# Two layers of gated FFNs around a sparse-attention mixer, then normalisation

A Trainium2 kernel in Tile, and a series of changes to it. Each change is traced through the code, then its result is given.

The kernel runs two layers of FFN, attention mixer and FFN over 256 rows, keeping x resident in SBUF, and ends with an RMS norm in `finish`. `loader` brings weights into "raw" tiles, and `splitter` splits those wrapped in a `Unit` into high and low F32R halves (`whi`, `wlo`, six slots each), which `prod` and `prod_t` multiply as three matmuls into PSUM banks. `Norm.turn` transposes x on TensorE and writes scaled `xhi` and `xlo`, while the row factor `rs` is applied after the products. Python generators under `Flow` model engine times at build and fix the order in which instructions are issued; `fl.get` and `fl.put` count slots, and `Event` marks when data is ready. The framework derives the semaphores from the tiles' reads and writes, and a tile gets its slot at its first write.

## The inputs

The reference program's inputs, by name, type and shape:

~~~text
x: float32 [1, 256, 1024]
ffa_norm: float32 [2, 1024]
ffa_w_gate: float32 [2, 1024, 2816]
ffa_w_up: float32 [2, 1024, 2816]
ffa_w_down: float32 [2, 2816, 1024]
mix_norm: float32 [2, 1024]
w_in: float32 [2, 1024, 2840]
cmp_pos_k: float32 [2, 32, 64]
cmp_k_w1: float32 [2, 2048, 256]
cmp_k_w2: float32 [2, 256, 64]
cmp_pos_v: float32 [2, 32, 64]
cmp_v_w1: float32 [2, 2048, 256]
cmp_v_w2: float32 [2, 256, 64]
moba_out_norm: float32 [2, 512]
nsa_out_norm: float32 [2, 512]
w_out: float32 [2, 1024, 1024]
ffb_norm: float32 [2, 1024]
ffb_w_gate: float32 [2, 1024, 2816]
ffb_w_up: float32 [2, 1024, 2816]
ffb_w_down: float32 [2, 2816, 1024]
final_norm: float32 [1024]
~~~

## The kernel

This version passes the check below. Parts that the changes do not touch are left out, as marked.

~~~python
from contextlib import ExitStack
import concourse.bass as bass
import concourse.tile as tile
from concourse import mybir
from concourse._compat import with_exitstack
from concourse.masks import make_identity
F32 = mybir.dt.float32
F32R = mybir.dt.float32r
I32 = mybir.dt.int32
BF16 = mybir.dt.bfloat16
AF = mybir.ActivationFunctionType
OP = mybir.AluOpType
AX = mybir.AxisListType
T = 2
D = 1024
KT = D // 128
FF = 2816
IN = 2840
HD = 64
NH = 8
EPS = 1e-6
BIG = 1e30
TH = 0.2
SEQ = "A Q B D v k M E F n m".split()
PROJ = {"A": (2048, 512), "Q": (1536, 512), "B": (2560, 280), "D": (0, 512), "E": (512, 512), "F": (1024, 512)}
SLOPES = [2.0 ** -(h + 1) for h in range(NH)]
GELU_C, GELU_K = 0.7978845608028654, 0.044715
TAIL = 2
NSA = "1 0".split()
MOBA = "0 1".split()
RB = 0
RA = 1
BAL = 0.4
TH0 = 2.0
COLD = 5.0
WARM = 8
ARRIVE = [4.4, 5.2, 6.7, 7.4], [8.9, 9.6, 11.1, 11.8]
ARRIVE_X = [3.5, 5.9, 8.1, 10.3]
HOP = 0.3
PLANS = ("g0 u0 g2 11 u2 51 21 31 g4 61 71 13 u4 41 53 23 33 h5 63 73 43".split(),) + (
    "g0 u0 11 g2 51 21 31 u2 61 71 13 g4 41 53 23 33 u4 63 73 h5 43".split(),) * 3
AC = 0.1
DV = 0.06
class Event:
    def __init__(self):
        self.t = None
    def set(self, t):
        self.t = t
class Flow:
    def __init__(self):
        self.clock = 1.4
        self.eng = {"act": 2.9, "dve": 1.0}
        self.pools = {}
        self.threads = []
        self.count = 0
    def pool(self, tag, items):
        self.pools[tag] = [(0.0, i) for i in items]
    def get(self, tag):
        return ("get", tag)
    def put(self, tag, item=0, at=None):
        self.pools[tag].append((self.clock if at is None else at, item))
    def pe(self, c):
        self.clock += c if self.clock > COLD else 2 * c
        return self.clock + HOP
    def on(self, e, c, after=0.0):
        self.eng[e] = max(self.eng[e], self.clock, after) + c
        return self.eng[e] + HOP
    def dve(self, n, after=0.0):
        return self.on("dve", DV + n * 0.00104, after)
    def act(self, n, more=0.0):
        return self.on("act", AC + n * 0.00083 + more)
    def spawn(self, gen, rank=0):
        self.count += 1
        self.threads.append([rank, self.count, gen, self.clock])
    def due(self, req):
        if isinstance(req, Event):
            return req.t
        if isinstance(req, tuple):
            p = self.pools[req[1]]
            return min(t for t, _ in p) if p else None
        return req
    def step(self, th):
        req, val = th[3], None
        if isinstance(req, tuple):
            p = self.pools[req[1]]
            i = min(range(len(p)), key=lambda j: p[j][0])
            val = p.pop(i)[1]
        try:
            r = th[2].send(val)
            th[3] = self.clock if r is None else r
        except StopIteration:
            self.threads.remove(th)
# ... lines 93 to 106 left out
def hybrid_kernel(ctx, tc, x_in, ffa_norm, ffa_w_gate, ffa_w_up, ffa_w_down, mix_norm, w_in,
# ... lines 108 to 111 left out
    PS = bass.MemoryType.PSUM
    consts = ctx.enter_context(tc.tile_pool(name="consts", bufs=1))
    big = ctx.enter_context(tc.tile_pool(name="big", bufs=1))
    wts = ctx.enter_context(tc.tile_pool(name="wts", bufs=4))
    work = ctx.enter_context(tc.tile_pool(name="work", bufs=7))
    mid = ctx.enter_context(tc.tile_pool(name="mid", bufs=8))
    small = ctx.enter_context(tc.tile_pool(name="small", bufs=3))
    psum = ctx.enter_context(tc.tile_pool(name="psum", bufs=4, space=PS))
    ctx.enter_context(tc.manual_schedule())
    fl = Flow()
    NRAW, NW, NP = 5, 6, 5
# ... lines 123 to 125 left out
    def bank(tag, bufs):
        return psum.tile([128, 512], F32, name=tag, tag=tag, bufs=bufs)
    def tbank():
        return bank("tb", 2)
    def wk(shape, name):
        return work.tile(shape, F32, name=name, tag="work")
    def md(shape, name, bufs):
        return mid.tile(shape, F32, name=name, tag=name, bufs=bufs)
    x = consts.tile([128, T, D], F32, name="x")
    gall = consts.tile([128, 64], F32, name="gall")
    ident = consts.tile([128, 128], F32, name="ident")
    ones = consts.tile([128, 128], F32, name="ones")
    def raw_tile():
        return wts.tile([128, 2048], F32, name="raw", tag="raw", bufs=NRAW)
    class Raw:
        def __init__(self, src, a, b, loads=1):
            self.src, self.a, self.b, self.loads = src, a, b, loads
            self.landed = [Event() for _ in range(4)]
            raws.append(self)
        def rows(self, i, n):
            m = self.a * self.b // 4
            return self.tile[:, i * m:(i + n) * m]
    class Sum:
        def __init__(self, raw, src, before):
            self.raw, self.src, self.before = raw, src, before
            self.a, self.b, self.rows = raw.a, raw.b, raw.rows
            self.landed = [Event() for _ in range(4)]
            sums_.append(self)
    class Unit:
        def __init__(self, raw, done=True, fine=False, grouped=False):
            self.raw, self.a, self.b = raw, raw.a, raw.b
            self.done, self.grouped = done, grouped
            self.step = 1 if fine or grouped else 2
            self.ready, self.halves = [Event() for _ in range(4)], []
            self.over = Event()
            units_.append(self)
        def part(self, i):
            k = self.a // 2
            return [z[:, i % k * self.b:(i % k + 1) * self.b] for z in self.halves[i // k]]
        def when(self, i):
            return self.ready[4 * (i + 1) // self.a - 1]
    raws, units_, sums_ = [], [], []
    def order(src, a, b, loads=1, **k):
        return Unit(Raw(src, a, b, loads), fine=loads > 1, **k)
    def split(raw, hi, lo, n):
        nc.scalar.activation(hi, raw, AF.Copy)
        t = fl.act(n)
        nc.vector.tensor_tensor(lo, raw, hi.bitcast(F32), OP.subtract)
        return max(t, fl.dve(n))
    def loader():
        for j, u in enumerate(raws):
            yield fl.get("raw")
            n = u.a * u.b
            u.tile = raw_tile()
            dst = u.tile[:, :n].rearrange("p (a b) -> p a b", a=u.a)
            if isinstance(u.src, list):
                o = 0
                for s in u.src:
                    w = s.shape[-1]
                    nc.sync.dma_start(dst[:, :, o:o + w], s)
                    o += w
            else:
                for i in range(u.loads):
                    k = u.a // u.loads
                    if j == 0 and i == 2:
                        load_x(1)
                    if j == 1 and i % 2 == 0:
# ... lines 193 to 202 left out
    def adder():
        for z in sums_:
            yield z.before.over
            r = z.raw
            nc.gpsimd.dma_start(r.tile[:, :r.a * r.b].rearrange("p (a b) -> p a b", a=r.a), z.src, accum_op=OP.add)
            loader.last = max(fl.clock + 2.0, loader.last) + 3.1
            for e in z.landed:
                e.set(loader.last + 2.0)
    def splitter():
        def view(u, z, i, turned=False):
            m = u.a * u.b // 4
            z = z[:, i % 2 * m:(i % 2 + u.step) * m]
            if not u.grouped:
                return z
            return z.rearrange("p (r g d) -> p g r d" if turned else "p (g r d) -> p g r d", r=4, g=2)
        def source(u, i):
            src = u.raw.rows(i, u.step)
            return src.rearrange("p (g r d) -> p g r d", g=2, r=4) if u.grouped else src
        def low(u, i, t):
            hi, lo = u.halves[i // 2]
            nc.vector.tensor_tensor(view(u, lo, i, True), source(u, i), view(u, hi.bitcast(F32), i, True), OP.subtract)
            e = fl.dve(u.step * u.a * u.b // 4, after=t)
            for j in range(i, i + u.step):
                u.ready[j].set(e)
            if i + u.step == 4:
                u.over.set(e)
                if u.done:
                    fl.put("raw", 0, e)
        last = None
        for u in units_:
            for i in range(0, 4, u.step):
# ... lines 234 to 238 left out
                if i % 2 == 0:
                    yield fl.get("w")
                    u.halves.append(tuple(wts.tile([128, 1024], F32R, name=z, tag=z, bufs=NW) for z in ("whi", "wlo")))
# ... lines 242 to 245 left out
    def copy(dst, src, n):
        if fl.eng["act"] + 0.1 < fl.eng["dve"]:
            nc.scalar.activation(dst, src, AF.Copy)
            return fl.act(n)
        nc.vector.tensor_copy(dst, src)
        return fl.dve(n)
    def free_w(u=None):
        fl.put("w", 0)
    def cols(w, c0, n, kh):
        return w[kh * 512:(kh + 1) * 512, c0:c0 + n].rearrange("(k p) n -> p k n", p=128)
    def prod3(ps, xh, xl, wh, wl, first, last):
        nc.tensor.matmul(ps, xh, wh, start=first, stop=False, skip_group_check=True)
        nc.tensor.matmul(ps, xh, wl, start=False, stop=False, skip_group_check=True)
        nc.tensor.matmul(ps, xl, wh, start=False, stop=last, skip_group_check=True)
        fl.pe(3 * (0.0133 + wh.shape[-1] / 2400))
    def prod(ps, xs, t, k, u, i, sl, first, last):
        xh, xl = (z[:, k, t * 128:(t + 1) * 128] for z in xs)
        wh, wl = (z[:, sl] for z in u.part(i))
        prod3(ps, xh, xl, wh, wl, first, last)
    def prod_t(ps, j, xs, k, u, i, c, first, last):
        ps = ps[:, j * 256:(j + 1) * 256]
        wh, wl = (z[:, c * 128:(c + 1) * 128] for z in u.part(i))
        nc.tensor.matmul(ps, wh, xs[0][:, k], start=first and j == 0, stop=False, skip_group_check=True)
        nc.tensor.matmul(ps, wh, xs[1][:, k], start=False, stop=False, skip_group_check=True)
        nc.tensor.matmul(ps, wl, xs[0][:, k], start=False, stop=last, skip_group_check=True)
        fl.pe(3 * 0.12)
    def newton(parts, n, y):
        w = y.shape[-1]
        v = small.tile([128, w], F32, name="v", tag="v")
        u = small.tile([128, w], F32, name="u", tag="u")
        nc.vector.tensor_scalar(v, parts[0], 0.5 / n, 0.5 * EPS, op0=OP.mult, op1=OP.add)
        for p in parts[1:]:
            nc.vector.scalar_tensor_tensor(v, p, 0.5 / n, v, op0=OP.mult, op1=OP.add)
        nc.vector.tensor_scalar(y.bitcast(I32), v.bitcast(I32), -0.5,
                                float(0x5f3759df - (1 << 22) - (1 << 31)), op0=OP.mult, op1=OP.add)
        for _ in range(3):
            if w == 1:
                nc.vector.scalar_tensor_tensor(u, y, v, y, op0=OP.mult, op1=OP.mult)
            else:
                nc.vector.tensor_tensor(u, y, y, OP.mult)
                nc.vector.tensor_tensor(u, u, v, OP.mult)
            nc.vector.scalar_tensor_tensor(y, u, 1.5, y, op0=OP.subtract, op1=OP.mult)
        return fl.on("dve", 1.9 if w == 1 else 2.2)
    def spread(dst, r, e):
        w = r.shape[-1]
        yield e
        yield fl.get("work")
        d = wk([128, 512], "diag")
        for i in range(w):
            nc.vector.tensor_scalar(d[:, i * 128:(i + 1) * 128], ident, r[:, i:i + 1], None, op0=OP.mult)
        yield fl.dve(w * 128, 0.1)
        yield fl.get("tb")
        ps = tbank()
        nc.tensor.matmul(ps[:, :w * 128], ones, d[:, :w * 128], start=True, stop=True)
        yield fl.pe(0.215 * w)
        fl.put("work")
        e = copy(dst, ps[:, :w * 128], w * 128)
        fl.put("tb", 0, e)
        return e
    class Norm:
        def __init__(self, gi, wide=False):
            self.gi, self.wide = gi, wide
            self.xs = (big.tile([128, KT, 256], F32R, name="xhi", tag="xhi"),
                       big.tile([128, KT, 256], F32R, name="xlo", tag="xlo"))
            self.rs = small.tile([128, T], F32, name="rs", tag="rs", bufs=4)
            self.ss = small.tile([128, 2, T], F32, name="ss2", tag="ss2")
            if wide:
                self.rsb = mid.tile([128, 256], F32, name="rsb", tag="rsb", bufs=1)
            self.turned = {(k, t): Event() for k in range(KT) for t in range(T)}
            self.scaled, self.spread = Event(), Event()
            self.count = 0
        def gain(self, k):
            return gall[:, self.gi + k:self.gi + k + 1]
        def turn(self, ks, ts, e=0.0):
            yield e
            yield fl.get("tb")
            ps = tbank()
            n = 128 * len(ts)
            for i, k in enumerate(ks):
                for t in ts:
                    nc.tensor.transpose(ps[:, i * n + (t - ts[0]) * 128:i * n + (t - ts[0] + 1) * 128],
                                        x[:, t, k * 128:(k + 1) * 128], ident)
            yield fl.pe(0.44)
            sl = slice(ts[0] * 128, ts[0] * 128 + n)
            es = []
            for i, k in enumerate(ks):
                nc.scalar.activation(self.xs[0][:, k, sl], ps[:, i * n:(i + 1) * n], AF.Copy, scale=self.gain(k))
                es.append(fl.act(n))
            for i, k in enumerate(ks):
                nc.vector.scalar_tensor_tensor(self.xs[1][:, k, sl], ps[:, i * n:(i + 1) * n], self.gain(k),
                                               self.xs[0][:, k, sl].bitcast(F32), op0=OP.mult, op1=OP.subtract)
                e = fl.dve(n, es[i])
                for t in ts:
                    self.turned[k, t].set(e)
            fl.put("tb", 0, e)
        def squares(self, t, c, e=0.0):
            yield e
            self.count += 1
            last = self.count == 2 * T
            yield fl.get("work")
            junk = wk([128, 512], "junk")
            nc.scalar.activation(junk, x[:, t, c * 512:(c + 1) * 512], AF.Square, accum_out=self.ss[:, c, t:t + 1])
            e = fl.act(512, 0.2)
            fl.put("work", 0, e)
            if last:
                yield e
                e = newton([self.ss[:, 0], self.ss[:, 1]], D, self.rs)
                self.scaled.set(e)
                if self.wide:
                    self.spread.set((yield from spread(self.rsb, self.rs, e)))
        def pair(self, t, c):
            yield from self.turn(range(4 * c, 4 * c + 4), (t,))
            fl.spawn(self.squares(t, c))
    def ffn_units(wg, wu, wd, plan, first):
        us = {}
        chain = {}
        def block(c, m, kh):
            return cols((wg, wu)[m], c * 512, 512, kh)
        def step(key, c, p, m, kh, end):
            src = block(c, m, kh)
            if key not in chain:
                chain[key] = (Raw(src, 4, 512), None)
                r = chain[key][0]
            else:
                r = Sum(chain[key][0], src, chain[key][1])
            us[p, c] = Unit(r, done=end)
            chain[key] = (chain[key][0], us[p, c])
        for z in plan:
            kind, c = z[0], int(z[1:])
            if kind in "gu":
                m = "gu".index(kind)
                for kh in range(2):
                    us[z, kh] = order(block(c, m, kh), 4, 512, loads=4 if first and z == plan[0] else 1)
            elif kind == "h":
                for kh in range(2):
# ... lines 381 to 383 left out
            elif kind in "37":
                step(("y", c), c, kind, *{"3": (1, 1), "7": (1, 0)}[kind], z == [q for q in plan if q[0] in "37" and q[1:] == z[1:]][-1])
            else:
                step(("z", c), c, kind, 0, 1, True)
        for j in range(11):
            src = wd[j * 256:(j + 1) * 256].rearrange("(i p) n -> p i n", i=2)
            us["d", j] = order(src, 2, 1024)
        return us
    def ffn(us, nm, nxt, plan, last=False):
        hs = (big.tile([128, 22, 256], F32R, name="hhi", tag="hhi"),
              big.tile([128, 22, 256], F32R, name="hlo", tag="hlo"))
        rs = [nm.rs[:, t:t + 1] for t in range(T)]
        neg = small.tile([128, T], F32, name="neg", tag="neg", bufs=2)
        ev = {(c, t): Event() for c in range(6) for t in range(T)}
        sgs, forms, evs = {}, {}, {}
        inner = [i for i, z in enumerate(plan) if z[0] in "1234567"]
        def event(*k):
            return evs.setdefault(k, Event())
        def factors():
            yield nm.scaled
            nc.vector.tensor_scalar(neg, nm.rs, -1.0, None, op0=OP.mult)
            fl.on("dve", 0.15)
        def sums():
            for k in range(KT):
                for t in range(T):
                    yield nm.turned[k, t]
            yield nm.scaled
            yield fl.clock + 1.0
            blocks = []
            for t in range(T):
                for c in range(2):
                    yield fl.get("p")
                    a = md([128, 512], "p", NP)
                    h, l = (z[:, 4 * c:4 * c + 4, t * 128:(t + 1) * 128].bitcast(F32) for z in nm.xs)
                    nc.vector.tensor_tensor(a.rearrange("p (k c) -> p k c", k=4), h, l, OP.add)
                    yield fl.dve(512)
                    blocks.append(a)
            a11, a12, a21, a22 = blocks
            ho, lo = ([big.tile([128, 4, 256], F32R, name="f" + z, tag=z).rearrange(
                "p a b -> p (a b)").rearrange("p (f n) -> p f n", f=2) for z in tags]
                for tags in (("nhi", "ohi"), ("nlo", "olo")))
            for o, p, q, op in ((a22, a22, a21, OP.subtract), (a21, a11, a21, OP.subtract),
                                (a11, a22, a11, OP.add), (a12, a11, a12, OP.subtract)):
                nc.vector.tensor_tensor(o, p, q, op)
                yield fl.dve(512)
            for i, (f, z) in enumerate((("5", a22), ("6", a11), ("3", a12), ("7", a21))):
                h, l = ho[i // 2][:, i % 2], lo[i // 2][:, i % 2]
                nc.scalar.activation(h, z, AF.Copy)
                yield fl.act(512)
                nc.vector.tensor_tensor(l, z, h.bitcast(F32), OP.subtract)
                e = fl.dve(512)
                fl.put("p", 0, e)
                forms[f] = [y.rearrange("p (k c) -> p k c", k=4) for y in (h, l)]
                event("form", f).set(e)
        def gated(sg, src, t):
            yield nm.scaled
            nc.scalar.activation(sg, src, AF.Silu, scale=rs[t])
            return fl.act(src.shape[-1], 0.1)
        def turn(c, t, h, e, tag="work"):
            n = h.shape[-1] // 128
            yield e
# ... lines 445 to 458 left out
        def gate(c, t, ps, tag):
            yield fl.clock + HOP
            yield fl.get("work")
            sg = wk([128, 512], "sg")
            e = yield from gated(sg, ps, t)
            fl.put(tag, 0, e)
            sgs[c, t] = sg
            event("sg", c, t).set(e)
        def up(c, t, ps, tag):
            yield fl.clock + HOP
            yield event("sg", c, t)
            sg = sgs.pop((c, t))
            nc.vector.scalar_tensor_tensor(sg, ps, rs[t], sg, op0=OP.mult, op1=OP.mult)
            e = fl.dve(512)
            fl.put(tag, 0, e)
            yield from turn(c, t, sg, e)
        def both(c, t, ps, tag):
            yield fl.clock + HOP
            yield fl.get("work")
            sg = wk([128, 256], "sg")
            yield (yield from gated(sg, ps[:, :256], t))
            nc.vector.scalar_tensor_tensor(sg, ps[:, 256:], rs[t], sg, op0=OP.mult, op1=OP.mult)
            e = fl.dve(256)
            fl.put(tag, 0, e)
            yield from turn(c, t, sg, e)
        def plain(z, tag, first):
            c, then = int(z[1:]), {"g": gate, "u": up, "h": both}[z[0]]
            ps = {}
            for kh in range(2):
                u = us[z, kh]
                order_ = [(t, i) for t in range(T) for i in range(4)] if first else [(t, i) for i in range(4) for t in range(T)]
                for t, i in order_:
                    k = kh * 4 + i
                    yield nm.turned[k, t]
                    yield u.when(i)
                    if k == 0:
                        yield fl.get(tag)
                        ps[t] = bank(tag, 4 if tag == "acc" else 2)
                    prod(ps[t], nm.xs, t, k, u, i, slice(0, 512), k == 0, k == KT - 1)
                    if k == KT - 1:
                        fl.spawn(then(c, t, ps[t], tag))
                    yield
                    if t and i % 2:
                        free_w()
        bk = {}
        def rest(c):
            yield event("P1", c)
            yield fl.get("p")
            s = md([128, 512], "p", NP)
            nc.scalar.activation(s, bk["a", c], AF.Copy)
            e = fl.act(512)
            event("a", c).set(e)
            yield event("P5", c)
            yield fl.get("p")
            w = md([128, 512], "p", NP)
            nc.scalar.activation(w, bk["c", c], AF.Copy)
            e1 = fl.act(512)
            event("c", c).set(e1)
# ... lines 517 to 546 left out
        def gate0(c):
            yield event("P2", c)
            yield from gate(c, 0, bk["a", c], "acc")
        def product(p, c):
# ... lines 551 to 557 left out
            if p in "124":
                left = [z[:, k0:k0 + 4, t * 128:(t + 1) * 128] for z in nm.xs]
                for k in range(k0, k0 + 4):
                    yield nm.turned[k, t]
            else:
                yield event("form", p)
                left = forms[p]
            if not start:
                yield event(key, c)
            for i in range(4):
                yield u.when(i)
                if i == 0 and start:
                    yield fl.get("acc")
                    bk[key, c] = bank("acc", 4)
                wh, wl = u.part(i)
                prod3(bk[key, c], left[0][:, i], left[1][:, i], wh, wl, start and i == 0, i == 3)
                yield
                if i % 2:
                    free_w()
            event("P" + p, c).set(fl.clock + HOP)
        if inner:
            fl.spawn(factors())
            fl.spawn(sums(), 1)
        for i, z in enumerate(plan):
            if z[0] in "1234567":
                yield from product(z[0], int(z[1:]))
            else:
                yield from plain(z, "sb" if inner and i > inner[0] else "acc", i == 0)
        if last:
            yield from last()
        pd = {}
        def down(j, t, cs, free):
            u = us["d", j]
            yield ev[j // 2, t]
            for c in cs:
                if j == 0:
                    yield fl.get("acc")
                    pd[t, c] = bank("acc", 4)
                for i in range(2):
                    k = 2 * j + i
                    yield u.when(i)
                    prod(pd[t, c], hs, t, k, u, i, slice(c * 512, (c + 1) * 512), k == 0, k == 21)
                    yield
            if free:
                free_w()
                free_w()
        def close(t, c):
            sl = slice(c * 512, (c + 1) * 512)
            yield fl.clock + HOP
            nc.vector.scalar_tensor_tensor(x[:, t, sl], pd[t, c], 0.5, x[:, t, sl],
                                           op0=OP.mult, op1=OP.add)
            e = fl.dve(512)
            fl.put("acc", 0, e)
            yield e
            nxt(t, c)
        for j in range(11 - TAIL):
            for t in range(T):
                yield from down(j, t, (0, 1), t == 1)
        ends = [(t, c) for t in range(T) for c in range(2)]
        if not last:
            ends = [(t, c) for c, t in ends]
        for i, (t, c) in enumerate(ends):
            for j in range(11 - TAIL, 11):
                yield from down(j, t, (c,), i == 3)
            fl.spawn(close(t, c))
    tab = {}
    def tables():
        dist = wk([128, 256], "dist")
        nc.gpsimd.iota(dist, pattern=[[-1, 256]], base=128, channel_multiplier=1,
                       allow_small_or_imprecise_dtypes=True)
        far = wk([128, 256], "far")
        nc.vector.tensor_scalar(far, dist, 0.0, BIG, op0=OP.is_lt, op1=OP.mult)
        bias = consts.tile([128, NH, 256], BF16, name="bias")
        tab["bias"] = bias
        for h in range(NH):
            nc.vector.scalar_tensor_tensor(bias[:, h], dist, SLOPES[h], far, op0=OP.mult, op1=OP.add)
            yield fl.dve(256) + 1.0
        dc = md([128, T, 16], "p", NP)
# ... lines 636 to 639 left out
        ok = consts.tile([128, T, 16], F32, name="cok")
        nc.vector.tensor_scalar(ok, dc, 0.0, None, op0=OP.is_ge)
        bc = consts.tile([128, T, 4, 2, 16], F32, name="cbias")
# ... lines 643 to 648 left out
        def inside(name, shape, pattern, width):
            v = md(shape, "p", NP)
            nc.gpsimd.iota(v, pattern=pattern, base=0, channel_multiplier=1,
                           allow_small_or_imprecise_dtypes=True)
            lo = md(shape, "p", NP)
            nc.vector.tensor_scalar(lo, v, 0.0, None, op0=OP.is_ge)
            m = consts.tile(shape, F32, name=name)
            nc.vector.tensor_scalar(lo, lo, 0.5, None, op0=OP.mult)
            nc.vector.scalar_tensor_tensor(m, v, float(width), lo, op0=OP.is_lt, op1=OP.mult)
            return m
        quad = consts.tile([128, 32], F32, name="quad")
# ... lines 660 to 666 left out
        def proj(name, c0, n):
            for kh in range(2):
                us[name, kh] = order(cols(win, c0, n, kh), 4, n, grouped=name in "QDE")
        def direct(name, w1):
            us[name] = [Raw(w1[h * 1024:(h + 1) * 1024].rearrange("(j p) c -> p j c", p=128), 8, 256)
                        for h in range(2)]
# ... lines 673 to 687 left out
    def mixer(l, us, nm, nxt):
        bias = tab["bias"]
        xs, rs = nm.xs, [nm.rs[:, t:t + 1] for t in range(T)]
        b1 = big.tile([128, 5632], F32, name="m1", tag="hhi")
        b2 = big.tile([128, 5632], F32, name="m2", tag="hlo")
# ... lines 693 to 727 left out
        k1 = big.tile([128, 2, 512], F32R, name="k1", tag="nhi")
        k2 = big.tile([128, 2, 512], F32R, name="k2", tag="nlo")
        qs = [big.tile([128, 4, 256], F32R, name="qs", tag=z) for z in ("ohi", "olo")]
        E = {}
        def event(*k):
            return E.setdefault(k, Event())
# ... lines 734 to 742 left out
        def positions():
            yield fl.clock + 6.0
            yield fl.get("tb")
            ps = tbank()
            for b in range(2):
                nc.tensor.transpose(ps[:, b * 16:(b + 1) * 16], prs[b], ident[:16, :16])
            yield fl.pe(0.2)
            nc.vector.tensor_copy(posT, ps[:, :32].rearrange("p (b c) -> p b c", b=2))
            e = fl.dve(32)
            fl.put("tb", 0, e)
            event("pos").set(e)
        def project(name, n, evac):
            ps = {}
            for kh in range(2):
                u = us[name, kh]
                for t in range(T):
# ... lines 759 to 769 left out
                    if kh == 1:
                        fl.spawn(evac(t, ps[t]))
        def project_t(name, dst, key, scale):
            ps = {}
            left = [2]
# ... lines 775 to 831 left out
        def twice(z):
            return z.rearrange("p (g d) -> p g d", g=2)[:, :, None, :].to_broadcast([128, 2, 2, 64])
# ... lines 834 to 864 left out
        def evac_v(t, ps):
            yield nm.scaled
            yield fl.clock + HOP
            nc.scalar.activation(vm[:, t], ps, AF.Copy, scale=rs[t])
            e = fl.act(512, 0.1)
            fl.put("acc", 0, e)
            event("vm", t).set(e)
        class Group:
            def __init__(self, left, close):
                self.left, self.close, self.o = left, close, None
                self.asked, self.open = False, Event()
                self.begun = set()
        def apply(grp, e, t, ents, pp, sums, gate, late):
            n = 128 * (t + 1)
            yield e
            f = small.tile([128, 4], F32, name="f", tag="f", bufs=8)[:, :len(ents)]
# ... lines 881 to 889 left out
            for i in range(len(ents)):
                p = pp[:, i * n:(i + 1) * n]
                if fl.eng["act"] + 0.2 + BAL < fl.eng["dve"]:
                    wait.append(i)
                else:
                    nc.vector.tensor_scalar(p, p, f[:, i:i + 1], None, op0=OP.mult)
# ... lines 896 to 936 left out
        def tile_p(t, ents, scores, gate, late, grp, free):
# ... lines 938 to 940 left out
            sums = small.tile([128, 4], F32, name="sums", tag="sums", bufs=10)[:, :len(ents)]
            ms = []
            for i, (h, _) in enumerate(ents):
                p = pp[:, i * n:(i + 1) * n]
                m = small.tile([128, 1], F32, name="m", tag="m", bufs=24)
# ... lines 946 to 953 left out
        def rows(h):
            return slice(h // 4 * 64, h // 4 * 64 + 64)
        def nsa_scores(sp, h, t):
            g, r = h // 4, h % 4
            q = qs[g][:, r, t * 128:(t + 1) * 128]
            if t == 0:
                out = sp.rearrange("p (b c) -> p b c", b=2)
                a, b = (z[:, g].rearrange("p (b c) -> p b c", b=2)[:, :, :128] for z in (k1, k2))
            else:
                out, a, b = sp, k1[:, g], k2[:, g]
            nc.tensor.matmul(out, q, a, start=True, stop=False)
            nc.tensor.matmul(out, q, b, start=False, stop=True)
            return fl.pe(0.227 * (t + 1))
        done = [8]
        def nsa_pair(t, h):
# ... lines 969 to 996 left out
            for k, (en, sc, gt) in enumerate(jobs):
                def free(e, last=k == len(jobs) - 1):
                    for _ in range((t + 1) * last):
                        fl.put("sb", 0, e)
# ... lines 1001 to 1021 left out
        def moba_job(t):
            sets = [(0, 1, 2, 3)] if t == 0 else [(0, 1), (2, 3)]
            grp = Group(2 * len(sets), moba_close(t))
            for heads in sets:
                fl.spawn(moba_heads(grp, t, heads), RB)
        def nsa_close(t):
            def close(grp, e):
                yield e
                event("on", t).set(e)
            return close
        def moba_close(t):
            def close(grp, e):
                yield from out_stage(grp, e, t, "m")
            return close
        def blocks(b):
            yield event("pos")
            for t in range(T):
# ... lines 1039 to 1124 left out
        def cmp_heads(t):
# ... lines 1126 to 1137 left out
            m = small.tile([128, 8], F32, name="cm", tag="cm")
# ... lines 1139 to 1175 left out
        def out_tiles(key):
            if key not in outs:
                outs[key] = tuple(big.tile([128, 4, 256], F32R, name=z, tag=z)
                                  for z in (("nhi", "nlo") if key == "n" else ("ohi", "olo")))
            return outs[key]
        ngrp = [Group(4 * (t + 1), nsa_close(t)) for t in range(T)]
        def out_stage(grp, e, t, key):
# ... lines 1183 to 1188 left out
            def parts():
                yield event("S")
                hi, lo = (z[:, :, t * 128:(t + 1) * 128] for z in out_tiles(key))
                nc.scalar.activation(hi, og, AF.Copy)
                yield fl.act(512)
                nc.vector.tensor_tensor(lo, og, hi.bitcast(F32), OP.subtract)
                e = fl.dve(512)
                fl.put("work", 0, e)
                event("ot", key, t).set(e)
# ... lines 1198 to 1213 left out
            ro = small.tile([128, 1], F32, name="ro", tag="ro", bufs=4)
# ... lines 1215 to 1218 left out
        ros = {}
        def out_prod(half, key, last):
            for t in range(T):
                yield event("ot", key, t)
# ... lines 1223 to 1234 left out
        def out_close(key, t, c, ps, last):
            yield fl.clock + HOP
            yield event("ro", key, t)
            sl = slice(c * 512, (c + 1) * 512)
            nc.vector.scalar_tensor_tensor(x[:, t, sl], ps, ros[key, t], x[:, t, sl], op0=OP.mult, op1=OP.add)
            e = fl.dve(512)
            fl.put("acc", 0, e)
            if last:
                yield e
                nxt(t, c)
# ... lines 1245 to 1248 left out
        for k in SEQ:
            if k in turned:
                yield from project_t(k, *turned[k])
            elif k in PROJ:
                yield from project(k, PROJ[k][1], evacs[k])
                if k == "A":
                    fl.spawn(blocks(0))
                    fl.spawn(blocks(1))
                    for t in NSA:
                        for h in range(0, 8, 2):
# ... lines 1259 to 1263 left out
                        fl.spawn(cmp_heads(t))
            elif k == "M":
                for t in MOBA:
                    moba_job(int(t))
            else:
                yield from out_prod(0 if k == "m" else 1, k, k == SEQ[-1])
    def finish(t, c, box, g):
        if c == 0:
            box["ss"] = small.tile([128, 2], F32, name="ss", tag="ss")
        ss = box["ss"]
        yield fl.get("p")
        junk = md([128, 512], "p", NP)
        nc.scalar.activation(junk, x[:, t, c * 512:(c + 1) * 512], AF.Square, accum_out=ss[:, c:c + 1])
        e = fl.act(512, 0.2)
        fl.put("p", 0, e)
        yield e
        if c == 0:
            return
        r = small.tile([128, 1], F32, name="rs1", tag="rs1", bufs=2)
        yield newton([ss[:, :1], ss[:, 1:]], D, r)
        for c in range(2):
            sl = slice(c * 512, (c + 1) * 512)
            yield fl.get("work")
            y = wk([128, 512], "y")
            nc.vector.scalar_tensor_tensor(y, x[:, t, sl], r, g[c], op0=OP.mult, op1=OP.mult)
            yield fl.dve(512)
            (nc.sync, nc.scalar)[c].dma_start(out[0, t * 128:(t + 1) * 128, sl], y)
            fl.put("work")
    layers = []
    for l in range(2):
        layers.append(("ff", 8 * l, (ffa_w_gate[l], ffa_w_up[l], ffa_w_down[l])))
        layers.append(("mix", 16 + 8 * l, l))
        layers.append(("ff", 32 + 8 * l, (ffb_w_gate[l], ffb_w_up[l], ffb_w_down[l])))
    units = []
    plans = iter(PLANS)
    for i, (kind, _, w) in enumerate(layers):
        if kind == "ff":
            plan = next(plans)
            units.append((ffn_units(*w, plan, i == 0), plan))
        else:
            units.append(mixer_units(w))
    def load_x(q):
        sl = slice(q * 256, (q + 1) * 256)
        nc.sync.dma_start(x[:, :, sl], x_in[0].rearrange("(t p) d -> p t d", t=T)[:, :, sl])
    def start_x(q):
        yield ARRIVE_X[q]
        yield from norms[0].turn((2 * q, 2 * q + 1), range(T))
        if q == 3:
            for t in range(T):
                for c in range(2):
                    fl.spawn(norms[0].squares(t, c, 14.0 + 2 * t + c))
    def gains_in():
        gr = wk([128, 128], "gr")[:64]
        g1 = wk([128, 128], "g1")
        nc.scalar.dma_start(g1[:8], ffa_norm[0].rearrange("(k p) -> k p", p=128))
        warm = small.tile([128, 1], F32, name="v", tag="v")
        nc.scalar.activation(warm, ones[:, :1], AF.Square)
        for o, n, a in ((0, 16, ffa_norm), (16, 16, mix_norm), (32, 16, ffb_norm),
                        (48, 8, moba_out_norm), (56, 8, nsa_out_norm)):
            nc.gpsimd.dma_start(gr[o:o + n], a.rearrange("l (k p) -> (l k) p", p=128))
        return g1, gr
    def turn_gains(g1, gr):
        yield 3.4
        yield fl.get("tb")
        ps = tbank()
        nc.tensor.transpose(ps[:, :8], g1[:8], ident[:8, :8])
        nc.vector.tensor_copy(gall[:, :8], ps[:, :8])
        fl.put("tb", 0, fl.dve(8))
        yield 20.0
        yield fl.get("tb")
        ps = tbank()
        nc.tensor.transpose(ps[:, :64], gr, ident[:64, :64])
        yield fl.pe(0.11)
        nc.vector.tensor_copy(gall[:, 8:], ps[:, 8:64])
        fl.put("tb", 0, fl.dve(64))
    def main():
        for i, (kind, _, w) in enumerate(layers):
            last = i + 1 == len(layers)
            box = {}
            def nxt(a, c, box=box, i=i, last=last):
                if last:
                    fl.spawn(finish(a, c, box.setdefault(a, {}), box["g"]))
                else:
                    if len(norms) < i + 2:
                        kind2, gi, _ = layers[i + 1]
                        norms.append(Norm(gi, kind2 == "mix"))
                    fl.spawn(norms[i + 1].pair(a, c))
            def gains_out(box=box):
                box["g"] = []
                for c in range(2):
                    yield fl.get("p")
                    g = md([128, 512], "p", NP)
                    nc.gpsimd.dma_start(g, bass.AP(tensor=final_norm.tensor, offset=final_norm.offset + 512 * c,
                                                   ap=[[0, 128], [1, 512]]))
                    box["g"].append(g)
            if kind == "ff":
                us, plan = units[i]
                yield from ffn(us, norms[i], nxt, plan, gains_out if last else None)
            else:
                yield from mixer(w, units[i], norms[i], nxt)
            while not last and len(norms) < i + 2:
                yield fl.clock + 0.5
    load_x(0)
    nc.vector.memset(ones, 1.0)
    make_identity(nc, ident)
    gr = gains_in()
    def warm():
        yield fl.get("acc")
        ps = bank("acc", 4)
        while fl.clock < WARM:
            nc.tensor.matmul(ps[:, :128], ones, ident, start=True, stop=True)
            fl.pe(0.215)
            yield fl.clock
        fl.put("acc")
    norms = [Norm(0)]
    fl.spawn(warm(), 9)
    fl.spawn(turn_gains(*gr))
    for q in range(4):
        fl.spawn(start_x(q))
    fl.spawn(loader(), 3)
    fl.spawn(splitter(), 4)
    fl.spawn(adder(), 3)
    fl.spawn(main(), 5)
    def late():
        yield 40.0
        yield from tables()
    fl.spawn(late(), 2)
    fl.run()
_INS = ['x', 'ffa_norm', 'ffa_w_gate', 'ffa_w_up', 'ffa_w_down', 'mix_norm', 'w_in',
# ... lines 1393 to 1395 left out
_OUTS = [((1, 256, 1024), 'float32')]
def kernel(**inputs):
# ... lines 1398 to 1401 left out
    from concourse.bass_utils import run_bass_kernel_spmd as _run
    nc = _bacc.Bacc("TRN2", target_bir_lowering=False, num_devices=1)
    arrays, args = {}, []
    for name in _INS:
        a = _np.ascontiguousarray(inputs[name])
        arrays[f"in_{name}_dram"] = a
        args.append(nc.dram_tensor(f"in_{name}_dram", a.shape, _mybir.dt.from_np(a.dtype), kind="ExternalInput").ap())
    for i, (shape, dtype) in enumerate(_OUTS):
        dt = _mybir.dt.from_np(_np.dtype(dtype))
        args.append(nc.dram_tensor(f"out_{i}_dram", shape, dt, kind="ExternalOutput").ap())
# ... lines 1412 to 1416 left out
~~~

## The check

Each version is built for the chip and then run in the instruction-level simulator with its race detector on. The run must end, and the outputs must be finite and agree with the reference within bounds. A version can fail by a data race (a PSUM bank conflict among them), a semaphore race, a deadlock, NaN or inf, wrong values, a read of memory that it has not written, or a refusal by the build. The simulator fills memory that was never written with NaN and refuses most reads of bytes that still belong to an earlier tile. Tile gives a tile its slot at its first write; tiles of one tag take their slots in the order in which the code first writes them, while other ready work may be reordered; a deadlock over slots is found when the kernel is built.

## Change 1, to the kernel above

~~~diff
--- before.py
+++ after.py
@@ -37,8 +37,7 @@
 ARRIVE = [4.4, 5.2, 6.7, 7.4], [8.9, 9.6, 11.1, 11.8]
 ARRIVE_X = [3.5, 5.9, 8.1, 10.3]
 HOP = 0.3
-PLANS = ("g0 u0 g2 11 u2 51 21 31 g4 61 71 13 u4 41 53 23 33 h5 63 73 43".split(),) + (
-    "g0 u0 11 g2 51 21 31 u2 61 71 13 g4 41 53 23 33 u4 63 73 h5 43".split(),) * 3
+PLANS = ("g0 u0 g1 u1 g2 u2 g3 u3 g4 u4 h5".split(),) * 4
 AC = 0.1
 DV = 0.06
 class Event:
@@ -161,7 +160,7 @@
             units_.append(self)
         def part(self, i):
             k = self.a // 2
-            return [z[:, i % k * self.b:(i % k + 1) * self.b] for z in self.halves[i // k]]
+            return [z.rearrange("p (a b) -> p a b", a=k)[:, i % k] for z in self.halves[i // k]]
         def when(self, i):
             return self.ready[4 * (i + 1) // self.a - 1]
     raws, units_, sums_ = [], [], []
@@ -303,7 +302,7 @@
         fl.put("tb", 0, e)
         return e
     class Norm:
-        def __init__(self, gi, wide=False):
+        def __init__(self, gi, wide=False, plain=False):
             self.gi, self.wide = gi, wide
             self.xs = (big.tile([128, KT, 256], F32R, name="xhi", tag="xhi"),
                        big.tile([128, KT, 256], F32R, name="xlo", tag="xlo"))
@@ -311,8 +310,10 @@
             self.ss = small.tile([128, 2, T], F32, name="ss2", tag="ss2")
             if wide:
                 self.rsb = mid.tile([128, 256], F32, name="rsb", tag="rsb", bufs=1)
+            self.plain = {} if plain else None
             self.turned = {(k, t): Event() for k in range(KT) for t in range(T)}
             self.scaled, self.spread = Event(), Event()
+            self.plained, self.left = Event(), KT * T
             self.count = 0
         def gain(self, k):
             return gall[:, self.gi + k:self.gi + k + 1]
@@ -337,6 +338,19 @@
                 e = fl.dve(n, es[i])
                 for t in ts:
                     self.turned[k, t].set(e)
+            if self.plain is not None:
+                for i, k in enumerate(ks):
+                    for t in ts:
+                        if (t, k // 4) not in self.plain:
+                            yield fl.get("p")
+                            self.plain[t, k // 4] = md([128, 512], "p", NP)
+                        b = i * n + (t - ts[0]) * 128
+                        nc.scalar.activation(self.plain[t, k // 4][:, k % 4 * 128:(k % 4 + 1) * 128],
+                                             ps[:, b:b + 128], AF.Copy, scale=self.gain(k))
+                        e = max(e, fl.act(128))
+                        self.left -= 1
+                if not self.left:
+                    self.plained.set(e)
             fl.put("tb", 0, e)
         def squares(self, t, c, e=0.0):
             yield e
@@ -394,6 +408,7 @@
               big.tile([128, 22, 256], F32R, name="hlo", tag="hlo"))
         rs = [nm.rs[:, t:t + 1] for t in range(T)]
         neg = small.tile([128, T], F32, name="neg", tag="neg", bufs=2)
+        half = small.tile([128, T], F32, name="half", tag="half", bufs=2)
         ev = {(c, t): Event() for c in range(6) for t in range(T)}
         sgs, forms, evs = {}, {}, {}
         inner = [i for i, z in enumerate(plan) if z[0] in "1234567"]
@@ -401,24 +416,15 @@
             return evs.setdefault(k, Event())
         def factors():
             yield nm.scaled
+            nc.vector.tensor_scalar(half, nm.rs, 0.5, None, op0=OP.mult)
             nc.vector.tensor_scalar(neg, nm.rs, -1.0, None, op0=OP.mult)
             fl.on("dve", 0.15)
         def sums():
             for k in range(KT):
                 for t in range(T):
                     yield nm.turned[k, t]
-            yield nm.scaled
-            yield fl.clock + 1.0
-            blocks = []
-            for t in range(T):
-                for c in range(2):
-                    yield fl.get("p")
-                    a = md([128, 512], "p", NP)
-                    h, l = (z[:, 4 * c:4 * c + 4, t * 128:(t + 1) * 128].bitcast(F32) for z in nm.xs)
-                    nc.vector.tensor_tensor(a.rearrange("p (k c) -> p k c", k=4), h, l, OP.add)
-                    yield fl.dve(512)
-                    blocks.append(a)
-            a11, a12, a21, a22 = blocks
+            yield nm.plained
+            a11, a12, a21, a22 = (nm.plain[t, c] for t in range(T) for c in range(2))
             ho, lo = ([big.tile([128, 4, 256], F32R, name="f" + z, tag=z).rearrange(
                 "p a b -> p (a b)").rearrange("p (f n) -> p f n", f=2) for z in tags]
                 for tags in (("nhi", "ohi"), ("nlo", "olo")))
@@ -575,8 +581,8 @@
                 if i % 2:
                     free_w()
             event("P" + p, c).set(fl.clock + HOP)
+        fl.spawn(factors())
         if inner:
-            fl.spawn(factors())
             fl.spawn(sums(), 1)
         for i, z in enumerate(plan):
             if z[0] in "1234567":
@@ -604,7 +610,7 @@
         def close(t, c):
             sl = slice(c * 512, (c + 1) * 512)
             yield fl.clock + HOP
-            nc.vector.scalar_tensor_tensor(x[:, t, sl], pd[t, c], 0.5, x[:, t, sl],
+            nc.vector.scalar_tensor_tensor(x[:, t, sl], pd[t, c], half[:, t:t + 1], x[:, t, sl],
                                            op0=OP.mult, op1=OP.add)
             e = fl.dve(512)
             fl.put("acc", 0, e)
@@ -1346,7 +1352,8 @@
                 else:
                     if len(norms) < i + 2:
                         kind2, gi, _ = layers[i + 1]
-                        norms.append(Norm(gi, kind2 == "mix"))
+                        norms.append(Norm(gi, kind2 == "mix", kind2 == "ff" and any(
+                            z[0] in "1234567" for z in units[i + 1][1])))
                     fl.spawn(norms[i + 1].pair(a, c))
             def gains_out(box=box):
                 box["g"] = []
@@ -1375,7 +1382,7 @@
             fl.pe(0.215)
             yield fl.clock
         fl.put("acc")
-    norms = [Norm(0)]
+    norms = [Norm(0, False, any(z[0] in "1234567" for z in units[0][1]))]
     fl.spawn(warm(), 9)
     fl.spawn(turn_gains(*gr))
     for q in range(4):
~~~

The change replaces PLANS with flat gate/up plans, rewrites Unit.part as a rearrange, adds optional `plain` copies to Norm for `sums`, and scales the down product in `close` by `half`, which is `nm.rs` times 0.5. Two things are to be checked: whether Unit.part addresses the columns that `splitter` wrote for every unit width, and whether each up product receives the factor `nm.rs` exactly once.

`view` writes a half at `z[:, i % 2 * m:(i % 2 + u.step) * m]` with `m = u.a * u.b // 4`. For 4 × 512 this fills columns 0:1024, and two equal parts start at 0 and 512, as written; a 2 × 1024 half is one part. `proj` makes units of 4 × `n`, and `PROJ` gives "B" as `(2560, 280)`. There m is 280 and a half holds columns 0:560. The new `part` cuts all 1024 columns in two, so the odd part starts at 512 and a 280-column operand ends at 792.

Columns 560:792 are never written in that `whi`. The first FFN has passed full 1024-column halves through the NW = 6 slots, so these bytes still belong to an earlier `whi`, and the first odd block of "B" reads them.

`up` and `both` already multiply by `rs[t]`, and `close` multiplies by `half`, which holds `rs` again. This second fault only makes x finite and wrong, which shows when outputs are compared; the refused read stops the run in the first mixer.

Verdict: it reads memory that it has not written, or goes out of bounds.

Result: the version read memory that it had not written, or went out of bounds.

~~~text
RuntimeError: Attempt to read data for sbuf tensor whi_1776 (id: 262) accessed memory that's potentially conflicting with
  - whi_1564 (line 240, id: 235)
~~~

## Change 2, to the kernel above

This one passes the check and is taken as given; a later change starts from it.

~~~diff
--- before.py
+++ after.py
@@ -37,8 +37,7 @@
 ARRIVE = [4.4, 5.2, 6.7, 7.4], [8.9, 9.6, 11.1, 11.8]
 ARRIVE_X = [3.5, 5.9, 8.1, 10.3]
 HOP = 0.3
-PLANS = ("g0 u0 g2 11 u2 51 21 31 g4 61 71 13 u4 41 53 23 33 h5 63 73 43".split(),) + (
-    "g0 u0 11 g2 51 21 31 u2 61 71 13 g4 41 53 23 33 u4 63 73 h5 43".split(),) * 3
+PLANS = ("g0 u0 g1 u1 g2 u2 g3 u3 g4 u4 h5".split(),) * 4
 AC = 0.1
 DV = 0.06
 class Event:
@@ -303,7 +302,7 @@
         fl.put("tb", 0, e)
         return e
     class Norm:
-        def __init__(self, gi, wide=False):
+        def __init__(self, gi, wide=False, plain=False):
             self.gi, self.wide = gi, wide
             self.xs = (big.tile([128, KT, 256], F32R, name="xhi", tag="xhi"),
                        big.tile([128, KT, 256], F32R, name="xlo", tag="xlo"))
@@ -311,8 +310,10 @@
             self.ss = small.tile([128, 2, T], F32, name="ss2", tag="ss2")
             if wide:
                 self.rsb = mid.tile([128, 256], F32, name="rsb", tag="rsb", bufs=1)
+            self.plain = {} if plain else None
             self.turned = {(k, t): Event() for k in range(KT) for t in range(T)}
             self.scaled, self.spread = Event(), Event()
+            self.plained, self.left = Event(), KT * T
             self.count = 0
         def gain(self, k):
             return gall[:, self.gi + k:self.gi + k + 1]
@@ -407,18 +408,8 @@
             for k in range(KT):
                 for t in range(T):
                     yield nm.turned[k, t]
-            yield nm.scaled
-            yield fl.clock + 1.0
-            blocks = []
-            for t in range(T):
-                for c in range(2):
-                    yield fl.get("p")
-                    a = md([128, 512], "p", NP)
-                    h, l = (z[:, 4 * c:4 * c + 4, t * 128:(t + 1) * 128].bitcast(F32) for z in nm.xs)
-                    nc.vector.tensor_tensor(a.rearrange("p (k c) -> p k c", k=4), h, l, OP.add)
-                    yield fl.dve(512)
-                    blocks.append(a)
-            a11, a12, a21, a22 = blocks
+            yield nm.plained
+            a11, a12, a21, a22 = (nm.plain[t, c] for t in range(T) for c in range(2))
             ho, lo = ([big.tile([128, 4, 256], F32R, name="f" + z, tag=z).rearrange(
                 "p a b -> p (a b)").rearrange("p (f n) -> p f n", f=2) for z in tags]
                 for tags in (("nhi", "ohi"), ("nlo", "olo")))
@@ -1346,7 +1337,8 @@
                 else:
                     if len(norms) < i + 2:
                         kind2, gi, _ = layers[i + 1]
-                        norms.append(Norm(gi, kind2 == "mix"))
+                        norms.append(Norm(gi, kind2 == "mix", kind2 == "ff" and any(
+                            z[0] in "1234567" for z in units[i + 1][1])))
                     fl.spawn(norms[i + 1].pair(a, c))
             def gains_out(box=box):
                 box["g"] = []
@@ -1375,7 +1367,7 @@
             fl.pe(0.215)
             yield fl.clock
         fl.put("acc")
-    norms = [Norm(0)]
+    norms = [Norm(0, False, any(z[0] in "1234567" for z in units[0][1]))]
     fl.spawn(warm(), 9)
     fl.spawn(turn_gains(*gr))
     for q in range(4):
~~~

## Change 3, on top of change 2

This one passes the check and is taken as given; some later changes start from it.

~~~diff
--- before.py
+++ after.py
@@ -338,6 +338,19 @@
                 e = fl.dve(n, es[i])
                 for t in ts:
                     self.turned[k, t].set(e)
+            if self.plain is not None:
+                for i, k in enumerate(ks):
+                    for t in ts:
+                        if (t, k // 4) not in self.plain:
+                            yield fl.get("p")
+                            self.plain[t, k // 4] = md([128, 512], "p", NP)
+                        b = i * n + (t - ts[0]) * 128
+                        nc.scalar.activation(self.plain[t, k // 4][:, k % 4 * 128:(k % 4 + 1) * 128],
+                                             ps[:, b:b + 128], AF.Copy, scale=self.gain(k))
+                        e = max(e, fl.act(128))
+                        self.left -= 1
+                if not self.left:
+                    self.plained.set(e)
             fl.put("tb", 0, e)
         def squares(self, t, c, e=0.0):
             yield e
~~~

## Change 4, to the kernel above

~~~diff
--- before.py
+++ after.py
@@ -486,7 +486,7 @@
             ps = {}
             for kh in range(2):
                 u = us[z, kh]
-                order_ = [(t, i) for t in range(T) for i in range(4)] if first else [(t, i) for i in range(4) for t in range(T)]
+                order_ = [(t, i) for t in range(T) for i in range(4)] if first and nm.gi else [(t, i) for i in range(4) for t in range(T)]
                 for t, i in order_:
                     k = kh * 4 + i
                     yield nm.turned[k, t]
@@ -1270,24 +1270,35 @@
     def finish(t, c, box, g):
         if c == 0:
             box["ss"] = small.tile([128, 2], F32, name="ss", tag="ss")
-        ss = box["ss"]
+            box["half"] = small.tile([128, 2], F32, name="sh", tag="sh")
+            box["y"] = []
+            if t == 0:
+                nc.scalar.activation(small.tile([128, 1], F32, name="v", tag="v"), ones[:, :1], AF.Sqrt)
+                fl.on("act", 1.5)
+        ss, sh = box["ss"], box["half"]
+        xv = x[:, t, c * 512:(c + 1) * 512]
         yield fl.get("p")
         junk = md([128, 512], "p", NP)
-        nc.scalar.activation(junk, x[:, t, c * 512:(c + 1) * 512], AF.Square, accum_out=ss[:, c:c + 1])
+        nc.scalar.activation(junk, xv, AF.Square, accum_out=ss[:, c:c + 1])
         e = fl.act(512, 0.2)
         fl.put("p", 0, e)
+        yield fl.get("work")
+        y = wk([128, 512], "y")
+        nc.vector.scalar_tensor_tensor(y, xv, 2.0 * c - 1.0, g[c], op0=OP.mult, op1=OP.mult)
+        fl.dve(512)
+        box["y"].append(y)
         yield e
         if c == 0:
             return
         r = small.tile([128, 1], F32, name="rs1", tag="rs1", bufs=2)
         yield newton([ss[:, :1], ss[:, 1:]], D, r)
-        for c in range(2):
-            sl = slice(c * 512, (c + 1) * 512)
-            yield fl.get("work")
-            y = wk([128, 512], "y")
-            nc.vector.scalar_tensor_tensor(y, x[:, t, sl], r, g[c], op0=OP.mult, op1=OP.mult)
-            yield fl.dve(512)
-            (nc.sync, nc.scalar)[c].dma_start(out[0, t * 128:(t + 1) * 128, sl], y)
+        for c, y in enumerate(box["y"]):
+            if c:
+                nc.vector.tensor_scalar(y, y, r, None, op0=OP.mult)
+            else:
+                nc.scalar.activation(y, y, AF.Copy, scale=r)
+        for c, y in enumerate(box["y"]):
+            (nc.sync, nc.scalar)[1 - c].dma_start(out[0, t * 128:(t + 1) * 128, c * 512:(c + 1) * 512], y)
             fl.put("work")
     layers = []
     for l in range(2):
~~~

The change reorders the first block's matmuls in the first layer, and makes `finish` form y from x and `g[c]` early, scale it by `r` later, and preload Sqrt. Two things are to be checked: whether `box["y"]` holds each row's two tiles in column order, and whether the factors applied to y multiply to `r` times `g[c]` for both values of c.

`ends` under `last` lists (t, 0) before (t, 1), and four `prod` calls separate their `close` threads, so `finish` starts for c = 0 first. It creates `box["y"]` and takes one "p" and one "work" slot before its append; c = 1 goes through the same steps later. Position 0 therefore holds columns 0:512 and position 1 holds 512:1024, and `enumerate` stores them there.

The early multiply is `nc.vector.scalar_tensor_tensor(y, xv, 2.0 * c - 1.0, g[c], op0=OP.mult, op1=OP.mult)`. Its scalar is 1.0 for c = 1 and -1.0 for c = 0. Afterwards the c = 0 tile gets `nc.scalar.activation(y, y, AF.Copy, scale=r)` and the c = 1 tile a multiply by `r`. `newton` makes `r` the positive inverse root, so no later step turns the sign back.

Columns 0:512 of all 256 rows leave as minus x times `r` times `g[0]`, each off by twice its own size, while the other columns are right. The Sqrt result lands in a "v" tile that nothing reads, and `sh` is never used.

Verdict: it gives wrong values.

Result: the version gave wrong values.

~~~text
output 0 (1, 256, 1024): relative error 1.419e+00 (under 2e-2 is asked for); farthest at (0, 112, 20): -39.444644927978516 for 39.444602966308594
~~~

## Change 5, on top of change 3

~~~diff
--- before.py
+++ after.py
@@ -160,7 +160,7 @@
             units_.append(self)
         def part(self, i):
             k = self.a // 2
-            return [z[:, i % k * self.b:(i % k + 1) * self.b] for z in self.halves[i // k]]
+            return [z.rearrange("p (a b) -> p a b", a=k)[:, i % k] for z in self.halves[i // k]]
         def when(self, i):
             return self.ready[4 * (i + 1) // self.a - 1]
     raws, units_, sums_ = [], [], []
~~~

The change makes Unit.part select its block by rearranging each whole half tile into `a // 2` equal parts, in place of slicing at multiples of `self.b`. Two things are to be checked: whether the parts start at the columns where `splitter` wrote them for every `a` and `b` in use, and whether each part has the width that `prod` and `prod_t` expect.

`splitter` packs blocks by their own width: `view` uses `m = u.a * u.b // 4` and writes from column `i % 2 * m`. A 4 × 512 unit has m = 512, and cutting 1024 by `a // 2` = 2 gives starts 0 and 512, the same columns. A down unit of 2 × 1024 has `a // 2` = 1, one whole part. `proj` orders `4, n`, and "B" in `PROJ` has n = 280: m is 280, the second block starts at 280, and each half ends at column 560. The rearranged odd part starts at 512 instead.

Each part is now 512 wide, where "B" has 280 columns. `prod` cuts it with `z[:, sl]`, so 280 columns of an odd part are 512:792; even one 128-column slice as in `prod_t` ends at 640. Both pass 560.

Nothing writes 560:1024 of a "B" half. The preceding FFN filled its halves to 1024, 22 units of 4 × 512 (20 for g and u, two for h5) and 11 of 2 × 1024 over NW = 6 slots, so these bytes belong to an earlier `whi`. The matmul's read of them is refused.

Verdict: it reads memory that it has not written, or goes out of bounds.

Result: the version read memory that it had not written, or went out of bounds.

~~~text
RuntimeError: Attempt to read data for sbuf tensor whi_1773 (id: 260) accessed memory that's potentially conflicting with
  - whi_1561 (line 240, id: 233)
~~~

## Change 6, to the kernel above

~~~diff
--- before.py
+++ after.py
@@ -486,7 +486,7 @@
             ps = {}
             for kh in range(2):
                 u = us[z, kh]
-                order_ = [(t, i) for t in range(T) for i in range(4)] if first else [(t, i) for i in range(4) for t in range(T)]
+                order_ = [(t, i) for t in range(T) for i in range(4)] if first and nm.gi else [(t, i) for i in range(4) for t in range(T)]
                 for t, i in order_:
                     k = kh * 4 + i
                     yield nm.turned[k, t]
@@ -1270,24 +1270,31 @@
     def finish(t, c, box, g):
         if c == 0:
             box["ss"] = small.tile([128, 2], F32, name="ss", tag="ss")
+            box["y"] = []
         ss = box["ss"]
+        xv = x[:, t, c * 512:(c + 1) * 512]
         yield fl.get("p")
         junk = md([128, 512], "p", NP)
-        nc.scalar.activation(junk, x[:, t, c * 512:(c + 1) * 512], AF.Square, accum_out=ss[:, c:c + 1])
+        nc.scalar.activation(junk, xv, AF.Square, accum_out=ss[:, c:c + 1])
         e = fl.act(512, 0.2)
         fl.put("p", 0, e)
+        yield fl.get("work")
+        y = wk([128, 512], "y")
+        nc.vector.tensor_tensor(y, xv, g[c], OP.mult)
+        fl.dve(512)
+        box["y"].append(y)
         yield e
         if c == 0:
             return
         r = small.tile([128, 1], F32, name="rs1", tag="rs1", bufs=2)
         yield newton([ss[:, :1], ss[:, 1:]], D, r)
-        for c in range(2):
-            sl = slice(c * 512, (c + 1) * 512)
-            yield fl.get("work")
-            y = wk([128, 512], "y")
-            nc.vector.scalar_tensor_tensor(y, x[:, t, sl], r, g[c], op0=OP.mult, op1=OP.mult)
-            yield fl.dve(512)
-            (nc.sync, nc.scalar)[c].dma_start(out[0, t * 128:(t + 1) * 128, sl], y)
+        for c, y in enumerate(box["y"]):
+            if c:
+                nc.vector.tensor_scalar(y, y, r, None, op0=OP.mult)
+            else:
+                nc.scalar.activation(y, y, AF.Copy, scale=r)
+        for c, y in enumerate(box["y"]):
+            (nc.sync, nc.scalar)[1 - c].dma_start(out[0, t * 128:(t + 1) * 128, c * 512:(c + 1) * 512], y)
             fl.put("work")
     layers = []
     for l in range(2):
~~~

The change reorders the first block's matmuls in the first layer, and makes `finish` multiply x by `g[c]` early, then scale both y tiles by `r` in place and store them. Two things are to be checked: whether `box["y"]` pairs each tile with its own output columns and its "work" slot is returned once, and whether the new `order_` keeps accumulation starts and `free_w` calls right.

`ends` under `last` puts (t, 0) before (t, 1), with four `prod` calls between them, 4 × 3 × (0.0133 + 512 / 2400) = 2.7 µs on the model's clock. `finish` for c = 0 thus starts first and goes through the same "p" and "work" steps to its append. `g` holds two of the NP = 5 "p" slots, and the four y tiles fit the seven "work" buffers. `enumerate(box["y"])` then pairs tile c with columns from `c * 512`. Per row two gets meet two `fl.put("work")`. Both tiles become x times `g[c]` times `r`, the product formed before.

`nm.gi` is 0 only in the first FFN, so only its g0 now alternates t inside i. `ps[0]` and `ps[1]` are separate [128, 512] F32 tiles, 2 KiB or one bank each. The Trainium skill's page "PSUM — Partial Sum Buffer" says a first matmul clears status bits only in its own bank, so neither start at `k == 0` disturbs the other sum. `free_w` still runs at t = 1 for i = 1 and i = 3, after all four reads of each half.

Verdict: it passes the check.

Result: the version passed the check.

## Change 7, on top of change 3

~~~diff
--- before.py
+++ after.py
@@ -408,6 +408,7 @@
               big.tile([128, 22, 256], F32R, name="hlo", tag="hlo"))
         rs = [nm.rs[:, t:t + 1] for t in range(T)]
         neg = small.tile([128, T], F32, name="neg", tag="neg", bufs=2)
+        half = small.tile([128, T], F32, name="half", tag="half", bufs=2)
         ev = {(c, t): Event() for c in range(6) for t in range(T)}
         sgs, forms, evs = {}, {}, {}
         inner = [i for i, z in enumerate(plan) if z[0] in "1234567"]
@@ -415,6 +416,7 @@
             return evs.setdefault(k, Event())
         def factors():
             yield nm.scaled
+            nc.vector.tensor_scalar(half, nm.rs, 0.5, None, op0=OP.mult)
             nc.vector.tensor_scalar(neg, nm.rs, -1.0, None, op0=OP.mult)
             fl.on("dve", 0.15)
         def sums():
@@ -579,8 +581,8 @@
                 if i % 2:
                     free_w()
             event("P" + p, c).set(fl.clock + HOP)
+        fl.spawn(factors())
         if inner:
-            fl.spawn(factors())
             fl.spawn(sums(), 1)
         for i, z in enumerate(plan):
             if z[0] in "1234567":
@@ -608,7 +610,7 @@
         def close(t, c):
             sl = slice(c * 512, (c + 1) * 512)
             yield fl.clock + HOP
-            nc.vector.scalar_tensor_tensor(x[:, t, sl], pd[t, c], 0.5, x[:, t, sl],
+            nc.vector.scalar_tensor_tensor(x[:, t, sl], pd[t, c], half[:, t:t + 1], x[:, t, sl],
                                            op0=OP.mult, op1=OP.add)
             e = fl.dve(512)
             fl.put("acc", 0, e)
@@ -1348,10 +1350,6 @@
                 if last:
                     fl.spawn(finish(a, c, box.setdefault(a, {}), box["g"]))
                 else:
-                    if len(norms) < i + 2:
-                        kind2, gi, _ = layers[i + 1]
-                        norms.append(Norm(gi, kind2 == "mix", kind2 == "ff" and any(
-                            z[0] in "1234567" for z in units[i + 1][1])))
                     fl.spawn(norms[i + 1].pair(a, c))
             def gains_out(box=box):
                 box["g"] = []
@@ -1361,13 +1359,14 @@
                     nc.gpsimd.dma_start(g, bass.AP(tensor=final_norm.tensor, offset=final_norm.offset + 512 * c,
                                                    ap=[[0, 128], [1, 512]]))
                     box["g"].append(g)
+            if not last:
+                kind2, gi, _ = layers[i + 1]
+                norms.append(Norm(gi, kind2 == "mix", kind2 == "ff" and any(z[0] in "1234567" for z in units[i + 1][1])))
             if kind == "ff":
                 us, plan = units[i]
                 yield from ffn(us, norms[i], nxt, plan, gains_out if last else None)
             else:
                 yield from mixer(w, units[i], norms[i], nxt)
-            while not last and len(norms) < i + 2:
-                yield fl.clock + 0.5
     load_x(0)
     nc.vector.memset(ones, 1.0)
     make_identity(nc, ident)
~~~

The change creates the next layer's Norm before the current layer runs, always spawns `factors`, and makes `close` scale the down product by `half`, which is `nm.rs` times 0.5. Two things are to be checked: whether the early Norm's `xhi` and `xlo` tiles leave the current layer's live tiles alone, and whether `nm.rs` enters the up path exactly once between `up` or `both` and `close`.

`Norm.__init__` calls `big.tile` for `xhi` and `xlo`, but a tile gets its slot at its first write. Those writes stand in `turn`, reached through `nxt` and `pair`. In an FFN `nxt` runs from `close`, spawned after the `plain` loop has issued every product that reads `nm.xs`. In the mixer it runs from `out_close` only when `last` is set, for the final entry of `SEQ`. The early call moves no write, so the current layer's operands stay whole.

`turn` scales `xhi` and `xlo` by `self.gain(k)` only, so the raw products lack `rs`. `gated` supplies it inside Silu with `scale=rs[t]`. For the up product, `up` and `both` multiply `ps` by `rs[t]`, which is the one factor needed; the hidden rows are complete there.

`factors` then stores `nm.rs` times 0.5 in `half`, and `close` multiplies `pd[t, c]` by `half[:, t:t + 1]`. Each row's FFN contribution becomes 0.5 times `rs` times the down product, where 0.5 alone belongs. `rs` is 1 / RMS of the row, so x is wrong in all four FFNs wherever it differs from 1.

Verdict: it gives wrong values.

Result: the version gave wrong values.

~~~text
output 0 (1, 256, 1024): relative error 8.744e-01 (under 2e-2 is asked for); farthest at (0, 111, 938): 11.384195327758789 for -24.227121353149414
~~~
